# A change to a kernel

A Trainium2 kernel in Tile. Each change is traced through the code before it is run; then its result is given, and at the end why.

## The inputs

From the reference program:

~~~python
D_MODEL = 1024
BATCH = 1
SEQ = 2048
DEPTH = 1
DEC_BATCH = 8
DEC_SEQ = 1
PAST_LEN = 16384
PAGE_SIZE = 128
MIX_W = D_MODEL
GROUP_W = MIX_W // 2
RET_HEADS = 4
RET_DK = GROUP_W // RET_HEADS
RET_DV = GROUP_W // RET_HEADS
HG_HEADS = 4
HG_DK = GROUP_W // HG_HEADS
HG_DV = GROUP_W // HG_HEADS
N_IN_COLS = 8 * GROUP_W
CHUNK = 64
ROPE_BASE = 10000.0
NORM_EPS = 1e-6
kernel_name = "retention_hgrn2_parallel_heads_step"
_drawn_inputs = setup_inputs
def setup_inputs(seed: int = 0) -> dict:
    key = jax.random.key(seed)
    ks = jax.random.split(key, 12)
    f32 = jnp.float32
    return {
        "x_prompt": jax.random.normal(ks[0], (BATCH, SEQ, D_MODEL), f32),
        "x_sample": jax.random.normal(ks[1], (DEC_BATCH, DEC_SEQ, D_MODEL), f32),
        "state_ret": 0.3 * jax.random.normal(ks[2], (DEPTH, DEC_BATCH, RET_HEADS, RET_DK, RET_DV), f32),
        "state_hgrn": 0.3 * jax.random.normal(ks[3], (DEPTH, DEC_BATCH, HG_HEADS, HG_DK, HG_DV), f32),
        "norm_g": 1.0 + 0.01 * jax.random.normal(ks[4], (DEPTH, D_MODEL), f32),
        "w_in": jax.random.normal(ks[5], (DEPTH, D_MODEL, N_IN_COLS), f32) * D_MODEL ** -0.5,
        "ret_norm_g": 1.0 + 0.01 * jax.random.normal(ks[6], (DEPTH, GROUP_W), f32),
        "hg_norm_g": 1.0 + 0.01 * jax.random.normal(ks[7], (DEPTH, GROUP_W), f32),
        "hg_lb": 0.5 * jax.random.normal(ks[8], (DEPTH + 1, GROUP_W), f32),
        "w_out": jax.random.normal(ks[9], (DEPTH, 2 * GROUP_W, D_MODEL), f32) * (2 * GROUP_W) ** -0.5 * 0.5,
        "final_norm_g": 1.0 + 0.01 * jax.random.normal(ks[10], (D_MODEL,), f32),
    }
def setup_inputs(seed=0):
    import zlib
    import numpy as np
    out = dict(_drawn_inputs(seed))
    spreads = {}
    factors = {'norm_g': 11.37, 'ret_norm_g': 63.413, 'hg_norm_g': 62.221, 'final_norm_g': 33.311}
    for name, (base, spread) in spreads.items():
        noise = np.random.default_rng([zlib.crc32(name.encode()), seed]).standard_normal(out[name].shape)
        drawn = base * np.exp(spread * noise) if base else spread * noise
        out[name] = __import__('jax').numpy.asarray(drawn.astype(out[name].dtype))
    for name, factor in factors.items():
        out[name] = (out[name] * factor).astype(out[name].dtype)
    return out
~~~

## The kernel

This version passes the check below. Parts that the changes do not touch are left out, as marked.

~~~python
from contextlib import ExitStack
import numpy as np
import concourse.bass as bass
import concourse.tile as tile
from concourse import mybir
from concourse._compat import with_exitstack
from concourse.masks import make_identity
F32 = mybir.dt.float32
F32R = mybir.dt.float32r
U8 = mybir.dt.uint8
AF = mybir.ActivationFunctionType
ALU = mybir.AluOpType
# ... lines 13 to 18 left out
HALF = T // 2
# ... lines 20 to 34 left out
def step_kernel(ctx, tc, a, out):
# ... lines 36 to 40 left out
    wp = ctx.enter_context(tc.tile_pool(name="wp", bufs=3))
    rawp = ctx.enter_context(tc.tile_pool(name="rawp", bufs=6))
# ... lines 43 to 60 left out
    w_sums_dram = [
        {op: dr.tile([P, 4, GW], F32, tag=f"ws{n}{op}", name=f"ws{n}{op}") for op in ("T1", "T2", "T3", "T4")}
# ... lines 63 to 86 left out
    lbraw = packed("hg_lb").rearrange("p (h two) -> p h two", two=2)
# ... lines 88 to 99 left out
    def hi_lo(h, l, src):
        act.activation(h, src, AF.Copy)
        dve.tensor_tensor(l, src, h.bitcast(F32), op=ALU.subtract)
    def split(r, name):
        h = wp.tile([P, D], F32R, tag="wh", name=name + "h")
        l = wp.tile([P, D], F32R, tag="wl", name=name + "l")
        hi_lo(h, l, r)
# ... lines 107 to 124 left out
    def w_fetch():
        n = len(w_ready)
        w_raw[n] = rawp.tile([P, D], F32, tag="raw", name=f"wr{n}")
# ... lines 128 to 158 left out
        r = rawp.tile([P, 2, 512], F32, tag="raw", name=f"xr{blk}{kp}")
# ... lines 160 to 164 left out
    def x_split(blk, kp, r):
        xh, xl = x_cur[blk]
        kk = slice(2 * kp, 2 * kp + 2)
        hi_lo(xh[:, kk, :512], xl[:, kk, :512], r)
    V_ORDER = [4, 5, 6, 7, 2, 3, 0, 1]
    TOK = V_ORDER + [1, 2, 4, 5, 3, 6, 7, 0] + list(range(8))
    N_V = len(V_ORDER)
    vctx = ExitStack()
    vq = vctx.enter_context(tc.tile_pool(name="vq", bufs=1))
# ... lines 174 to 185 left out
    for op in ("T2", "T3", "T1", "B22", "T4"):
        Bop[op] = [vt.tile([P, 4, GW], F32R, tag=op + t, name=op + t) for t in "hl"]
    b12 = [[wp.tile([P, 2, GW], F32R, tag="w" + t, name=f"B12{t}{n}") for n in range(2)] for t in "hl"]
    def wv(op, k):
        if op == "B12":
            return [t[k // 2][:, k % 2] for t in b12]
        return [t[:, k] for t in Bop[op]]
    bank_n = [0]
    def bank(shape, name, at=None):
        if at is not None:
            return ((ps_pj, ps_lv, ps_o)[at]).tile(shape, F32, tag=("pj", "lv", "o")[at], name=name)
# ... lines 197 to 202 left out
        xr[i] = [rawp.tile([P, 4, 2 * P], F32, tag="raw", name=f"xr{i}{j}") for j in range(2)]
# ... lines 204 to 207 left out
            sraw[i] = [rawp.tile([P, 2, 4, P], F32, tag="raw", name=f"S{n}_{i}") for n in range(2)]
            for n, r in enumerate(sraw[i]):
                sp.dma_start(r, s_dram[p][n])
    def spooled(i):
        return i >= 2 * N_V or (i >= N_V and TOK[i] not in TOK[:2])
    def same(i):
        return 0 < i < len(TOK) and TOK[i] == TOK[i - 1]
    def slot(i):
        return (i - sum(same(n) for n in range(i + 1))) % 2
# ... lines 217 to 219 left out
        st[i, j] = [vq.tile([P, GW], F32, tag="xn", name=f"xn{c}{h}", bufs=2) for h in range(2)]
# ... lines 221 to 246 left out
    def tok_ops(i, held=None, mid=None):
        store = held.append if held is not None else lambda f: f()
        r0, r1 = xr[i]
        for j, r in enumerate((r0, r1)):
# ... lines 251 to 259 left out
            hi_lo(ablk[0][:, bb], ablk[1][:, bb], ra)
# ... lines 261 to 267 left out
        ta, tb = (rawp.tile([P, 2, 4, P], F32, tag="raw", name=f"S{n}_{i}") for n in range(2))
        s2, s3, s1, s4 = ta[:, 0], ta[:, 1], tb[:, 0], tb[:, 1]
        dve.tensor_tensor(s1, a21, a22, op=ALU.add)
        dve.tensor_tensor(s2, s1, a11, op=ALU.subtract)
        dve.tensor_tensor(s3, a11, a21, op=ALU.subtract)
        dve.tensor_tensor(s4, a12, s2, op=ALU.subtract)
# ... lines 274 to 292 left out
    PRODUCTS = [("A11", "B11"), ("A12", "B21"), ("S2", "T2"), ("S3", "T3"), ("S1", "T1"), ("S4", "B22"), ("A22", "T4")]
# ... lines 294 to 298 left out
    CHAIN = [("A11", "B11", "a"), ("A12", "B21", "b"), ("S2", "T2", "a"), ("S1", "T1", "c"),
             ("S3", "T3", "a"), ("S4", "B22", "c"), ("A22", "T4", "a")]
    CHAIN_LAST = [("A11", "B11", "a"), ("A12", "B21", "b"), ("S2", "T2", "a"), ("A22", "T4", "d"),
                  ("S3", "T3", "a"), ("S4", "B22", "e"), ("S1", "T1", "c")]
    def turn(dst, src, cs, name):
        x = src.rearrange("p (h two d) -> p h two d", two=2, d=64)
        y = dst.rearrange("p (h two d) -> p h two d", two=2, d=64)
        t1, t2 = (vq.tile([P, GW], F32, tag="xn", name=f"t{n}{name}", bufs=2) for n in range(2))
        u = t2.rearrange("p (h two d) -> p h two d", two=2, d=64)
# ... lines 308 to 319 left out
        rot[i] = vq.tile([P, 2, P], F32, tag="rot", name=f"rot{i}", bufs=2)
        sp.dma_start(rot[i], a["rot"][TOK[i]])
    rot = {}
    def v_pair(i, after):
        n_set = i // N_V
# ... lines 325 to 354 left out
        for n, (x, w, b) in enumerate(CHAIN_LAST if last else CHAIN):
            first = b not in banks
            if first:
                banks[b] = bank([P, GW], f"pv{i}{b}", 0 if b == "a" else 2 if b == "b" and n_set < 2 else 1)
            ps = banks[b]
            for k in range(4):
                three(ps, av(i, x, k), wv(w, k), first and k == 0, k == 3, not first)
                if k == 1:
                    for f in after.get(n - 0.5, ()):
                        f()
            if n == 0:
                keep("s1", ps)
            elif n == 1:
                emit(ca, 0, ps, "s1")
            elif n == 2:
                keep("u2", ps)
            elif last:
                if n == 4:
                    keep("u3", ps)
                    emit(ca + 1, 0, banks["d"], "u3")
                elif n == 5:
                    dve.tensor_tensor(box["u2"], box["u2"], ps, op=ALU.add)
                elif n == 6:
                    emit(ca + 1, 1, ps, "u3")
                    emit(ca, 1, ps, "u2")
            elif n == 3:
                keep("p5", ps)
            elif n == 4:
                emit(ca + 1, 1, ps, "p5")
            elif n == 5:
                emit(ca, 1, ps, "u2")
            else:
                emit(ca + 1, 0, ps, None)
            for f in after.get(n, ()):
                f()
    q_wait = []
    def q_flip():
        c, o = q_wait.pop(0)
        pt = ps_tr.tile([P, 4, P], F32, tag="tr", name=f"pqt{c}")
        for h in range(NH):
            pe.transpose(pt[:, h], o[:, h * P : (h + 1) * P], ident)
        t = vq.tile([P, GW], F32, tag="vo", name=f"qt{c}", bufs=3)
        act.activation(t, pt.rearrange("p a b -> p (a b)"), AF.Copy)
        sp.dma_start(qt_dram[c], t)
    x0r = {}
    def tok_load0(i, k0):
        tag = {0: "s1", 4: "u2", 2: "rv", 6: "vo"}[k0]
        r = vq.tile([P, GW], F32, tag=tag, name=f"x0r{i}{k0}", bufs=3 if tag == "vo" else 1)
        x0r[i, k0] = r.rearrange("p (k t) -> p k t", k=2)
        sp.dma_start(x0r[i, k0], a["x_t"][V_ORDER[i], :, k0 : k0 + 2])
    def x_split0(i, k):
        r = x0r[i, k - k % 2][:, k % 2].rearrange("p (o t) -> p o t", t=P)
        if k < 4:
            parts = [(*(t[:, 3 * i, k] for t in ablk), r[:, 0]), (*(t[:, k] for t in a21[i]), r[:, 1])]
        else:
            parts = [(*(t[:, 3 * i + 1 : 3 * i + 3, k % 4] for t in ablk), r)]
        for h, l, x in parts:
            act.activation(h, x, AF.Copy, scale=g_in[:, k : k + 1])
            dve.scalar_tensor_tensor(
                l, x, g_in[:, k : k + 1], h.bitcast(F32), op0=ALU.mult, op1=ALU.subtract
            )
    wr = {}
    def wv_load(k, cuts=1):
        pl, tag = {3: (wp, "wh"), 7: (wp, "wl")}.get(k, (rawp, "raw"))
        wr[k] = pl.tile([P, 2, GW], F32, tag=tag, name=f"wvr{k}")
        for j in range(cuts):
            n = 2 // cuts
            sp.dma_start(
                wr[k][:, j * n : (j + 1) * n],
                a["w_v"][k, :, j * n * GW : (j + 1) * n * GW].rearrange("p (g n) -> p g n", n=GW),
            )
    def wv_split(k):
        for ty in range(2):
            h, l = wv(f"B{k // 4 + 1}{ty + 1}", k % 4)
            hi_lo(h, l, wr[k][:, ty])
    def w_sums(r0, r1):
        b11, b12, b21, b22 = (r[:, g] if hasattr(r, "shape") else r[g] for r in (r0, r1) for g in range(2))
        dve.tensor_tensor(b11, b12, b11, op=ALU.subtract)
        dve.tensor_tensor(b12, b22, b12, op=ALU.subtract)
        dve.tensor_tensor(b22, b22, b11, op=ALU.subtract)
        dve.tensor_tensor(b21, b21, b22, op=ALU.subtract)
        return ("T2", b22), ("T3", b12), ("T1", b11), ("T4", b21)
    def wv_comb(k):
# ... lines 438 to 443 stand in the diff
                tags = (f"zh{j}", f"zl{j}") if k % 2 else ("rk", "rg")
                wr[kk] = [vq.tile([P, GW], F32, tag=t, name=f"wgr{n}{kk}{t}") for t in tags]
                for g, r in enumerate(wr[kk]):
                    sp.dma_start(r, a[f"w_{n}"][kk, :, g * GW : (g + 1) * GW])
            else:
                wr[kk] = rawp.tile([P, 2, GW], F32, tag="raw", name=f"wgr{n}{kk}")
                sp.dma_start(wr[kk].rearrange("p g n -> p (g n)"), a[f"w_{n}"][kk])
    pgd = {}
    def wg_decode(n, k):
        if n not in pgd:
            pgd[n] = ps_o.tile([P, 256], F32, tag="o", name=f"pgd{n}")
        for kk in (k, k + 4):
            halves = wr[kk] if isinstance(wr[kk], list) else [wr[kk][:, g] for g in range(2)]
            four(pgd[n], xs[:, kk], halves, kk == 0, kk == KT - 1)
    def wg_spool(n, k):
        for op, r in w_sums(wr[k], wr[k + 4]):
            sp.dma_start(w_sums_dram[n][op][:, k], r)
    def wg_decode_out(n):
        t, u = (vq.tile([NB, GW], F32, tag="vo", name=f"gd{n}{ty}", bufs=3) for ty in range(2))
        for ty, x in enumerate((t, u)):
            for m in range(2):
                j = 2 * ty + m
                act.activation(x[:, m * 256 : m * 256 + 256], pgd[n][32 * j : 32 * j + NB], AF.Copy)
        act.activation(u, u, AF.Silu)
        hd = NH * (n - 1)
        (act if n == 1 else sp).dma_start(dg_dram[hd : hd + NH].rearrange("u b d -> b u d"), u.rearrange("b (u d) -> b u d", d=P))
        r = vq.tile([NB, GW], F32, tag="rv", name=f"gdr{n}")
        rotd = vq.tile([NB, GW], F32, tag="rk", name=f"rotd{n}")[:, :P]
        sp.dma_start(rotd, a["rotd"])
        turn(r, t, rotd, f"d{n}")
        dec_rot[n] = r
    dec_rot = {}
    def wg_decode_turn(n):
        pt = ps_tr.tile([P, NH, NB], F32, tag="tr", name=f"pdr{n}")
        for h in range(NH):
            pe.transpose(pt[:, h], dec_rot[n][:, h * P : (h + 1) * P], ident[:NB, :NB])
        act.activation((None, dq, dk)[n][:, :NH], pt, AF.Copy)
    wg_raw = {}
    def wg_fetch(m, op):
        wg_raw[op] = []
        g_sums = w_sums_dram[m]
        if op not in g_sums:
            k0, c0 = 4 * (int(op[1]) - 1), GW * (int(op[2]) - 1)
        for n in range(2):
            if op in g_sums:
                kk = slice(2 * n, 2 * n + 2)
                r = Bop[op][1][:, kk].bitcast(F32)
                pool.dma_start(r, g_sums[op][:, kk])
            else:
                r = rawp.tile([P, 2, GW], F32, tag="raw", name=f"wg{m}{op}{n}")
                kk = slice(k0 + 2 * n, k0 + 2 * n + 2)
                sp.dma_start(r, a[f"w_{m}"][kk, :, c0 : c0 + GW].rearrange("k p n -> p k n"))
            wg_raw[op].append(r)
    def wg_split(op):
        h, l = Bop[op]
        for n, r in enumerate(wg_raw[op]):
            kk = slice(2 * n, 2 * n + 2)
            hi_lo(h[:, kk], l[:, kk], r)
    def decode_inputs():
        msd = sm.tile([NB, 2], F32, tag="msd", name="msd")
        for h in range(2):
            r = vq.tile([NB, GW], F32, tag="xn", name=f"xns{h}", bufs=2)
            sp.dma_start(r, a["x_sample"][:, h * GW : (h + 1) * GW])
            act.activation(r, r, AF.Square, accum_out=msd[:, h : h + 1])
        pool.tensor_tensor(msd[:, 0:1], msd[:, 0:1], msd[:, 1:2], op=ALU.add)
        rsqrt_mean(rsd[:, 1:2], msd[:, 0:1], D, EPS)
        pool.tensor_scalar(rsd[:, 0:1], rsd[:, 1:2], KSCALE, None, op0=ALU.mult)
    def four(ps, x, w, first, last):
        for j in range(4):
            ww = w[j // 2] if isinstance(w, list) else w[:, j // 2 * 512 : j // 2 * 512 + 512]
            pe.matmul(
                ps[32 * j : 32 * j + x.shape[1]], x, ww[:, j % 2 * 256 : j % 2 * 256 + 256], start=first, stop=last
            )
    pvd = []
    def decode_values(k):
        if not pvd:
            pvd.append(bank([P, 256], "pvd"))
        four(pvd[0], xs[:, k], wr[k].rearrange("p a b -> p (a b)"), k == 0, k == KT - 1)
    def decode_values_out():
        for ty in range(2):
            t = vq.tile([NB, GW], F32, tag="vo", name=f"vd{ty}", bufs=3)
            for n in range(2):
                j = 2 * ty + n
                act.activation(t[:, n * 256 : n * 256 + 256], pvd[0][32 * j : 32 * j + NB], AF.Copy)
            dve.tensor_scalar(t, t, rsd[:, ty : ty + 1], None, op0=ALU.mult)
            sp.dma_start(vd_dram[ty], t)
    def decode_spread():
        pt = ps_tr.tile([P, NB], F32, tag="tr", name="prsd")
        pe.transpose(pt, rsd[:, 1:2].to_broadcast([NB, P]), ident[:NB, :NB])
        rb = sm.tile([P, NB], F32, tag="rbd", name="rbd", bufs=1)
        act.activation(rb, pt, AF.Copy)
        dve.tensor_tensor(xs, xs, rb.unsqueeze(1).to_broadcast([P, KT, NB]), op=ALU.mult)
    def x_decode():
        xh1, xl1 = x_cur[1]
        hi_lo(xh1[:, :, 512:520], xl1[:, :, 512:520], xs)
    def plain_out(i, c, ty, ps):
        cc = 2 * V_ORDER[i] + c
        o = vq.tile([P, GW], F32, tag="vo", name=f"vp{cc}{ty}", bufs=3)
        act.activation(o, ps, AF.Copy, scale=rs_all[:, cc : cc + 1])
        v_out(0, cc, ty, o)
    def plain_k(i, ps, c, ty, k, first, last):
        three(ps, av(i, f"A{c + 1}{k // 4 + 1}", k % 4), wv(f"B{k // 4 + 1}{ty + 1}", k % 4), first, last)
    tok_load0(0, 0)
    wv_load(0, 2)
    tok_load0(0, 4)
    wv_load(4, 2)
    for k in (0, 4):
        x_split0(0, k)
        wv_split(k)
    wv_load(1)
    wv_load(5)
    for k in (1, 5):
        x_split0(0, k)
        wv_split(k)
    tok_load0(0, 2)
    tok_load0(0, 6)
    wv_load(2)
    wv_load(6)
    sp.dma_start(pk, a["pack"])
    dve.tensor_tensor(xs, xs, g_in.unsqueeze(2).to_broadcast([P, KT, NB]), op=ALU.mult)
    stats(0)
    wv_load(3)
    wv_load(7)
    for kk in (2, 3):
        for k in (kk, kk + 4):
            x_split0(0, k)
            wv_split(k)
    for k in (0, 4, 2, 6):
        tok_load0(1, k)
    stats(1)
    stats(2)
    decode_inputs()
    for k in range(KT):
        x_split0(1, k)
    pv0 = {(c, ty): bank([P, GW], f"pv0{c}{ty}") for c in range(2) for ty in range(2)}
    for kk in range(4):
        for k in (kk, kk + 4):
            for ty in range(2):
                for c in range(2):
                    plain_k(0, pv0[c, ty], c, ty, k, k == 0, k == KT - 1)
        if kk == 3:
            for k in range(KT):
                decode_values(k)
    for c in range(2):
        for ty in range(2):
            plain_out(0, c, ty, pv0[c, ty])
    wv_comb(0)
# ... lines 591 to 597 stand in the diff
            for k in range(KT):
                plain_k(1, ps, c, ty, k, k == 0, k == KT - 1)
            plain_out(1, c, ty, ps)
            if (c, ty) == (0, 0):
                spread(2)
                held = []
                stats_load(3, 0)
                stats_sum(3, 0)
                stats_load(3, 1)
                tok_ops(2, held, lambda: stats_sum(3, 1))
                stats_end(3)
                tok_load(3)
# ... lines 610 to 616 stand in the diff
    act.activation(lb1, lbd, AF.Sigmoid, scale=-1.0)
    dve.tensor_scalar(lb1, lb1, 0.5, None, op0=ALU.mult)
    dve.tensor_tensor(lb, lb, lb1, op=ALU.add)
    dve.tensor_scalar(lbd, lb1, -1.0, None, op0=ALU.mult)
    lm = vq.tile([P, GW], F32, tag="rv", name="lm")[:, : len(SMALL) * 16]
    sp.dma_start(lm, a["lmask"])
    dve.tensor_copy(lmask, lm)
    x_raw = {}
    rk, rb_of = {}, {}
    zz = {}
    def r_begin():
        for x, tag in (("kT", "zl0"), ("rA", "zh1"), ("rS", "zl1")):
            zz[x] = vq.tile([P, GW], F32, tag=tag, name=x)
    heads = [slice(h * P, (h + 1) * P) for h in range(NH)]
    def r_load(c, x):
        pl, tag = (rawp, "raw") if (c, x) == (2 * N_V - 1, "g") else (vq, "r" + x)
        rb_of[c, x] = pl.tile([P, GW], F32, tag=tag, name=f"r{x}{c}")
        src = qt_dram[c] if x == "q" else vg_dram["vg".index(x)][c // CH]["vg".index(x)][c % CH]
        sp.dma_start(rb_of[c, x], src)
    def r_flip(c):
        pt = ps_tr.tile([P, 4, P], F32, tag="tr", name=f"pkt{c}")
        for h, cc in enumerate(heads):
            pe.transpose(pt[:, h], rk[c][:, cc], ident)
        act.activation(zz["kT"], pt.rearrange("p a b -> p (a b)"), AF.Copy)
        for h, cc in enumerate(heads):
            act.activation(rk[c][:, cc], rk[c][:, cc], AF.Copy, scale=gkd[:, h : h + 1])
    def r_score(c):
        pa = ps_o.tile([P, 4, P], F32, tag="o", name=f"par{c}")
        for h, cc in enumerate(heads):
            pe.matmul(pa[:, h], zz["kT"][:, cc], rb_of[c, "q"][:, cc], start=True, stop=True)
        for h, cc in enumerate(heads):
            dve.scalar_tensor_tensor(zz["rA"][:, cc], pa[:, h], gk[:, h : h + 1], causal, op0=ALU.mult, op1=ALU.mult)
    def r_update(c):
        pu = ps_o.tile([P, 4, P], F32, tag="o", name=f"pur{c}")
        for h, cc in enumerate(heads):
            pe.matmul(pu[:, h], rk[c][:, cc], rb_of[c, "v"][:, cc], start=True, stop=True)
        rb_of[c, "u"] = pu
    def r_out(c):
        po = ps_o.tile([P, 4, P], F32, tag="o", name=f"por{c}")
        for h, cc in enumerate(heads):
            pe.matmul(po[:, h], zz["rA"][:, cc], rb_of[c, "v"][:, cc], start=True, stop=c == 0)
            if c:
                pe.matmul(po[:, h], rb_of[c, "q"][:, cc], zz["rS"][:, cc], start=False, stop=True)
        pu = rb_of[c, "u"]
        for h, cc in enumerate(heads):
            if c:
                dve.scalar_tensor_tensor(zz["rS"][:, cc], zz["rS"][:, cc], GAMMA[h] ** P, pu[:, h], op0=ALU.mult, op1=ALU.add)
            else:
                dve.tensor_copy(zz["rS"][:, cc], pu[:, h])
        if c < 2 * N_V - 1:
            o = vq.tile([P, GW], F32, tag="vo", name=f"obr{c}", bufs=3)
        else:
            o = rawp.tile([P, GW], F32, tag="raw", name=f"obr{c}")
        ms = sm.tile([P, 4], F32, tag="oms", name=f"omr{c}")
        for h, cc in enumerate(heads):
            act.activation(o[:, cc], po[:, h], AF.Square, scale=P ** -0.5, accum_out=ms[:, h : h + 1])
        pool.tensor_tensor(ms, ms, epsg, op=ALU.add)
        pool.tensor_tensor(ms, ms, mhalf[:, :4], op=ALU.pow)
        rb_of[c, "o"] = o, po, ms
        if c < 2 * N_V - 1:
            r_norm(c)
    def r_norm(c):
        o, po, ms = rb_of[c, "o"]
        for h, cc in enumerate(heads):
            dve.scalar_tensor_tensor(
                o[:, cc], po[:, h], ms[:, h : h + 1], rb_of[c, "g"][:, cc], op0=ALU.mult, op1=ALU.mult
            )
    def r_turn(c):
        o = rb_of[c, "o"][0]
        pt = ps_tr.tile([P, 4, P], F32, tag="tr", name=f"potr{c}")
        for h, cc in enumerate(heads):
            pe.transpose(pt[:, h], o[:, cc], ident)
        for h, cc in enumerate(heads):
            act.activation(o[:, cc], pt[:, h], AF.Copy, scale=ng[:, h : h + 1])
        pool.dma_start(
            o_dram[:NH, :, c * P : (c + 1) * P].rearrange("h d t -> d h t"), o.rearrange("p (h t) -> p h t", t=P)
        )
    def r_last():
        sf = rawp.tile([P, GW], F32, tag="raw", name="sf")
        for h, cc in enumerate(heads):
# ... lines 697 to 700 left out
    def r_steps(p):
        ca, cb = 2 * p, 2 * p - 1
        cb = min(cb, 2 * N_V - 1)
        at = {}
        def put(n, *f):
            at.setdefault(n, []).extend(f)
        if p == N_V:
# ... lines 708 to 721 left out
        if p < N_V:
# ... lines 723 to 726 left out
            put(5 if 0 < p < N_V - 1 else 4.5 + d, lambda: r_score(ca), lambda: r_update(ca))
            if p:
                put(6, lambda: r_out(ca), lambda: r_load(ca + 1, "q"), lambda: r_load(ca + 1, "v"))
        if p == N_V - 1:
            put(6, lambda: r_flip(ca + 1))
        return at
# ... lines 733 to 735 left out
        S = rawp.tile([P, NB, P], F32, tag="raw", name=f"dS{hd}")
        vb = rawp.tile([P, NB, P], F32, tag="raw", name=f"dv{hd}")
        sp.dma_start(S, (a["state_ret"], a["state_hgrn"])[ty][0, :, h].rearrange("b d v -> d b v"))
        sp.dma_start(vb, vd_dram[ty, :, h * P : (h + 1) * P].partition_broadcast(P))
        dec["l", hd] = (S, vb)
    def d_mul(hd, n):
        ty, h = divmod(hd, NH)
        S, vb = dec["l", hd]
        if n == 0:
            kd = dk[:, hd].unsqueeze(2).to_broadcast([P, NB, P])
            dve.tensor_tensor(vb, vb, kd, op=ALU.mult)
        elif ty == 1:
            fd = df[:, hd].unsqueeze(2).to_broadcast([P, NB, P])
            dve.tensor_tensor(S, S, fd, op=ALU.mult)
    def d_add(hd):
        ty, h = divmod(hd, NH)
        S, vb = dec["l", hd]
        if ty == 0:
            dve.scalar_tensor_tensor(S, S, GAMMA[h], vb, op0=ALU.mult, op1=ALU.add)
        else:
            dve.tensor_tensor(S, S, vb, op=ALU.add)
    def d_pad(ty):
        if ty:
            x = pools["up"].tile([P, NH, 32], F32, tag="dqp", name="dqp")
        else:
            x = sm.tile([P, NH, 32], F32, tag="old", name="dqr", bufs=1)
        dve.tensor_copy(x[:, :, 8:32], zero.unsqueeze(1).to_broadcast([P, NH, 24]))
        dve.tensor_copy(x[:, :, 0:8], dq[:, ty * NH : ty * NH + NH])
        dec["q", ty] = x
    def d_mm(hd):
        S, vb = dec["l", hd]
        ty, h = divmod(hd, NH)
        q = pool if ty else sp
        sp.dma_start(out[("new_ret_sample", "new_hgrn_sample")[ty]][0, :, h].rearrange("b d v -> d b v"), S)
        if ty:
            e = pools["tp"].tile([P, 512], F32, tag="tmp", name=f"de{hd}")
            pt = ps_o.tile([P, 256], F32, tag="o", name=f"pd{hd}")
        else:
            e = vq.tile([P, GW], F32, tag="xn", name=f"de{hd}", bufs=2)
            pt = ps_tr.tile([P, 256], F32, tag="tr", name=f"pd{hd}")
        four(pt, dec["q", ty][:, h], S.rearrange("p b d -> p (b d)"), True, True)
        act.activation(e[:, :256], pt, AF.Copy)
        for i in range(2):
            q.dma_start(d_dram[hd, i::2], e[i : i + 103 : 34, i * P : i * P + P])
    wo_dram = {t: dr.tile([P, n, D], F32, tag=f"wo_{t}", name=f"wo_{t}") for t, n in (("h", 4), ("l", 4), ("l1", 2))}
    wo_pre = {}
    def wo_part(n):
        return (n // 2 + 6 if n < 4 else n // 2 - 2), slice(n % 2 * GW, n % 2 * GW + GW)
    def wo_pre_load(n):
        k, cc = wo_part(n)
        wo_pre[n] = [vq.tile([P, GW], F32R, tag=f"z{t}{n % 2}", name=f"wop{t}{n}") for t in "hl"]
        sp.dma_start(wo_pre[n][1].bitcast(F32), a["w_out"][k * P : (k + 1) * P, cc])
    def wo_pre_split(n):
        h, l = wo_pre[n]
        hi_lo(h, l, l.bitcast(F32))
    def wo_pre_store(n):
        k, cc = wo_part(n)
        for t, x in zip("hl", wo_pre[n]):
            if n >= 4:
                sp.dma_start(wo_dram[t][:, k, cc], x.bitcast(F32))
            elif t == "l":
                sp.dma_start(wo_dram["l1"][:, k - 6, cc], x.bitcast(F32))
    n_tok = len(TOK)
    SPLIT_AT = 3
    for i in range(2, n_tok):
        after = {n: [] for n in range(7)}
        m, j = i // N_V + 1, i % N_V
        if N_V <= i < 2 * N_V:
            after[3.5 if i > N_V + 1 else 4.5 if i > N_V else 5.5] = [q_flip]
        if N_V < i <= 2 * N_V:
            after.setdefault(2.5 if i < N_V + 3 else 1.5 if i < 2 * N_V else 2, []).append(q_flip)
        if i in (N_V, 2 * N_V):
            after[4 if i == N_V else 1] += [lambda m=i // N_V: wg_decode_turn(m)]
        if i == 2 * N_V:
            r_begin()
        if i >= 2 * N_V:
            for n, f in r_steps(i - 2 * N_V).items():
                after.setdefault(n, []).extend(f)
        if same(i + 1):
            for op in ("S1", "S2", "S3", "S4"):
                sop[i + 1, op] = sop[i, op]
        elif i + 1 < n_tok:
# ... lines 818 to 824 stand in the diff
            after[4 + late // 2] += [lambda i=i, t=tied: t(lambda: s_split(i + 1, 1))]
        if i + 2 < n_tok and not same(i + 2):
            at = 5 if i % N_V > 2 else 2
            if same(i + 1):
                at = 6
            after[at] += [lambda i=i: tok_load(i + 2)]
        if i + 2 < N_V:
            after[1] += [lambda i=i: behind(lambda: stats_sum(i + 2, 0)), lambda i=i: stats_load(i + 2, 1)]
            after[4] += [lambda i=i: behind(lambda: stats_sum(i + 2, 1)), lambda i=i: stats_end(i + 2)]
            if i + 3 < N_V:
                after[5] += [lambda i=i: stats_load(i + 3, 0)]
        if N_V <= i + 1 < n_tok:
            after[4] += [lambda i=i: rot_load(i + 1)]
        if i == 2:
            after[3] += [lambda: behind(decode_values_out)]
            after[2] += [decode_spread]
        if m < 3:
            if 2 <= j < 6:
                if m == 1:
                    if j == 2:
                        after[1] = [lambda m=m: behind(lambda: wg_load(m, 0))] + after[1]
                    if j < 5:
                        after[5] += [lambda m=m, k=j - 1: behind(lambda: wg_load(m, k))]
                else:
                    after[0] += [lambda m=m, k=j - 2: wg_load(m, k)]
                after[6 if m == 1 else 4] += [lambda m=m, k=j - 2: wg_decode(m, k), lambda m=m, k=j - 2: wg_spool(m, k)]
            if j == 7:
                after[0] += [lambda m=m: behind(lambda: wg_decode_out(m))]
                for n, (_, op, _) in enumerate(CHAIN):
                    if m == 1 and op == "B11":
                        continue
                    at = {"B21": 0, "B22": 3}.get(op, n) if m == 1 else n
                    after[at] = [lambda m=m, op=op: wg_fetch(m, op)] + after[at]
            if j == 6 and m == 1:
                after[1] += [lambda m=m: behind(lambda: wg_fetch(m, "B11"))]
        if i >= N_V - 1 and j in (7, 0) and i < n_tok - 1:
            for n, (_, op, _) in enumerate(CHAIN):
                if (n + SPLIT_AT) // 7 == (j + 1) % N_V:
                    after.setdefault(3 if n == 6 else 0.5 if n == 5 else (n + SPLIT_AT) % 7, []).append(
                        lambda op=op: behind(lambda: wg_split(op))
                    )
        if i == 2 * N_V + 2:
            after[0] += [lambda: d_pad(0)]
        hd = i - 2 * N_V - 2
        if 0 <= hd < NH:
            if hd == 1:
                after[3] += [lambda: behind(lambda: d_load(1))]
            else:
                after[2] += [lambda hd=hd: d_load(hd)]
        if 0 < hd < NH:
            after[5] += [lambda hd=hd: behind(lambda: d_mul(hd, 0))]
            after[6] += [lambda hd=hd: behind(lambda: d_add(hd))]
        if hd == 1:
            after[1] += [lambda: behind(lambda: d_mul(0, 0))]
            after[2] += [lambda: behind(lambda: d_add(0))]
        if 0 < hd <= NH:
            after[1 if hd > 1 else 3] += [lambda hd=hd: d_mm(hd - 1)]
        if N_V <= i < 2 * N_V:
            for n in range(12):
                for f, d in ((lambda n: behind(lambda: wo_pre_load(n)), 0), (lambda n: behind(lambda: wo_pre_split(n)), 2), (lambda n: behind(lambda: wo_pre_store(n)), 4)):
                    g = 7 + 4 * n + d
                    if g // 7 == i - N_V:
                        after[g % 7] += [lambda f=f, n=n: f(n)]
        if i == n_tok - 1:
            after[0] += [w_load]
            after[0] += [lambda: x_alloc(0), lambda: x_raw.update({(0, kp): x_load(0, kp) for kp in range(4)})]
            for kp, at in enumerate((1.5, 2.5, 3.5, 7)):
                if at > 6:
                    continue
                after.setdefault(at, [])
                after[at] += [lambda kp=kp: behind(lambda: x_split(0, kp, x_raw[0, kp]))]
            after[4] += [w_fetch]
        v_pair(i, after)
    ectx = ExitStack()
    rctx = ExitStack()
    pools = {}
    def scan_pools():
        vctx.close()
        pools["ep"] = ectx.enter_context(tc.tile_pool(name="ep", bufs=1, side="right"))
        pools["vp"] = ctx.enter_context(tc.tile_pool(name="vp", bufs=12))
        pools["tp"] = ctx.enter_context(tc.tile_pool(name="tp", bufs=4))
        up = pools["up"] = rctx.enter_context(tc.tile_pool(name="up", bufs=1))
        pools["A"] = up.tile([P, CH, P], F32, tag="Ah", name="Ah")
        dve.memset(pools["A"], 0.0)
        pools["S"] = [up.tile([P, P], F32, tag=f"S{u}", name=f"S{u}") for u in range(NH)]
    SEGS = {
# ... lines 911 to 1052 left out
    def hgrn_rec(half, h, u):
# ... lines 1054 to 1062 left out
        def views(b):
            return (
                qt.rearrange("p (n two b) -> p n two b", two=2, b=b),
                k[:, :HALF].rearrange("p (n two b) -> p n two b", two=2, b=b),
            )
        def spans(li):
            if li == 0:
                return f[:, :HALF]
            at = HALF - (HALF >> (li - 1))
            return box["fp"][:, at : at + (HALF >> li)]
        def products():
            box["fp"] = pools["ep"].tile([P, HALF], F32, tag="fp", name=f"fp{name}")
            for li in range(len(LEVELS)):
                two = spans(li).rearrange("p (n two) -> p n two", two=2)
                dve.tensor_tensor(spans(li + 1), two[:, :, 0], two[:, :, 1], op=ALU.mult)
            box["dec"] = sm.tile([P, CH], F32, tag="dec", name=f"dec{name}")
            dve.tensor_copy(box["dec"], spans(len(LEVELS)))
        def update(li):
# ... lines 1081 to 1083 left out
            two = spans(li).rearrange("p (n two) -> p n two", two=2)
            dve.tensor_tensor(
                kv[:, :, 0, :], kv[:, :, 0, :], two[:, :, 1:2].to_broadcast([P, nb, b]), op=ALU.mult
            )
            dve.tensor_tensor(
                qv[:, :, 1, :], qv[:, :, 1, :], two[:, :, 0:1].to_broadcast([P, nb, b]), op=ALU.mult
# ... lines 1090 to 1099 left out
        def small(dst, li, ss=None):
            b = LEVELS[li]
            m = 32 // (2 * b)
            for c in range(CH):
                for i in range(4):
                    at = c * P + 32 * i
                    if ss is None:
                        kk = k[:, at : at + 32]
                        n0 = (c * 4 + i) * m
                        qq = views(b)[0][:, n0 : n0 + m, 1, :]
                    else:
                        kk = ss[:, 512 + at : 512 + at + 32]
                        qq = ss[:, at // 2 : at // 2 + 16]
                    pe.matmul(dst[32 * i : 32 * i + 32, c], kk, qq, start=True, stop=True)
        def put(src, li):
# ... lines 1115 to 1117 left out
            dve.copy_predicated(
                box["Ab"].rearrange("p c (n two b) -> p c n two b", two=2, b=b)[:, :, :, 1, :],
# ... lines 1120 to 1122 left out
        def scores0():
# ... lines 1124 to 1133 left out
            put(pa[:, :, 1].rearrange("p c (n two b) -> p c n two b", two=2, b=1)[:, :, :, 1, :], 0)
# ... lines 1135 to 1144 left out
        def scores3():
            pl = ps_lv.tile([P, CH // 2, 96], F32, tag="lv", name=f"pl{name}5")
            ss = box["kept"]
            for n in range(CH // 2):
                for g in range(4):
                    i, e = divmod(g, 2)
                    at = (2 * n + e) * P + 64 * i
                    pe.matmul(
                        pl[32 * g : 32 * g + 32, n, 0:32], ss[:, 512 + at : 512 + at + 32],
                        ss[:, at // 2 : at // 2 + 32], start=True, stop=True,
                    )
            for n in range(CH // 2):
                for g in range(4):
                    e, j = divmod(g, 2)
                    at = (2 * n + e) * P
                    pe.matmul(
                        pl[32 * g : 32 * g + 32, n, 32:96], k[:, at + 32 * j : at + 32 * j + 32],
                        qt[:, at + 64 : at + P], start=True, stop=True,
# ... lines 1163 to 1200 left out
        traw[k] = [rawp.tile([P, 2, GW], F32, tag="raw", name=f"wot{k}{n}") for n in range(3)]
# ... lines 1202 to 1205 left out
    def t_sum(k, n):
        ra, rb, t = traw[k]
        if n == 0:
            dve.tensor_tensor(t[:, 1], rb[:, 1], ra[:, 1], op=ALU.subtract)
        elif n == 1:
            dve.tensor_tensor(ra[:, 1], ra[:, 1], ra[:, 0], op=ALU.subtract)
        elif n == 2:
            dve.tensor_tensor(t[:, 0], rb[:, 1], ra[:, 1], op=ALU.subtract)
        else:
            dve.tensor_tensor(ra[:, 0], t[:, 0], rb[:, 0], op=ALU.subtract)
# ... lines 1216 to 1246 left out
        wd[k] = rawp.tile([P, D], F32, tag="raw", name=f"wd{k}")
        before = next(i for i in reversed(nc.cur_bb.bb.instructions) if i.engine == sp.engine)
# ... lines 1249 to 1271 left out
    for hd, at in zip(range(NH, 2 * NH), (5.1, 5.45, 6.1, 6.45)):
        steps = [d_load, lambda hd: d_mul(hd, 0), lambda hd: d_mul(hd, 1), d_add]
        for f, d in zip(steps, (0, 0.1, 0.17, 0.24)):
            side_at.append((at + d, lambda f=f, hd=hd: f(hd)))
    for k, at in enumerate((0.35, 1.35, 2.35, 4.35)):
        steps = [t_load_raw] + [lambda k, n=n: t_sum(k, n) for n in range(4)]
        steps += [t_spool, t_keep, t_store]
        for f, d in zip(steps, (0, 0.12, 0.18, 0.24, 0.3, 0.4, 0.42, 0.54)):
            side_at.append((at + d, lambda f=f, k=k: f(k)))
    side_at.sort(key=lambda t: t[0])
    def side_steps(i):
        return [(at - i, f) for at, f in side_at if i <= at < i + 1]
# ... lines 1284 to 1290 left out
    def merge(fill, *recs):
        rec = sorted((t for r in recs for t in r), key=lambda t: t[0])
        total = sum(w for w, _ in fill)
        at, n = 0.0, 0
        for w, s in fill:
            while n < len(rec) and rec[n][0] * total <= at:
# ... lines 1297 to 1299 left out
            at += w
# ... lines 1301 to 1331 left out
        raw = {}
# ... lines 1333 to 1340 left out
    def wo_steps(i):
# ... lines 1342 to 1344 left out
        raw = {}
# ... lines 1346 to 1349 left out
            raw[j] = rawp.tile([P, D], F32, tag="raw", name=f"wor{4 * i + j}")
            sp.dma_start(raw[j], a["w_out"][(4 * i + j) * P : (4 * i + j + 1) * P, :])
        def part(j):
# ... lines 1353 to 1355 left out
            if j < 2:
                dve.tensor_tensor(ol[:, j], r, oh[:, j].bitcast(F32), op=ALU.subtract)
# ... lines 1358 to 1365 left out
        oc_raw[c] = rawp.tile([P, 8, P], F32, tag="raw", name=f"or{c}")
# ... lines 1367 to 1379 left out
    levels, rest, late = [], [], []
    tail = r_steps(N_V)
    tail_f = [lambda n=n: [f() for f in tail[n]] for n in sorted(tail)]
    for i in range(len(order)):
        fill, u = unit(i)
        fill = place(fill, [(at, lambda f=f: behind(f)) for at, f in side_steps(i)])
        if i == 0:
# ... lines 1387 to 1403 left out
            r_norm(2 * N_V - 1)
            fill.insert(8, (0, tail_f.pop(0)))
        merge(fill, levels, late)
        late = rest
# ... lines 1408 to 1412 left out
    def topv(op, k):
        if op in ("T1", "T2"):
            return [t[k] for t in (t1 if op == "T1" else t2)]
        return [t[:, k] for t in Top[op]]
    def t4_load():
        for x, t in zip("hl", Top["T4"]):
            sp.dma_start(t.bitcast(F32), t_dram[x][:, 0])
    def t3_load():
        sp.dma_start(Top["T3"][1].bitcast(F32), t_dram["r"][:, 1])
    def t3_split(n):
        kk = slice(2 * n, 2 * n + 2)
        h, l = (t[:, kk] for t in Top["T3"])
        hi_lo(h, l, l.bitcast(F32))
# ... lines 1426 to 1430 left out
    def t2_split(n):
        hi_lo(t2[0][n], t2[1][n], t2[1][n].bitcast(F32))
    def y_load(x_src, n, name):
        y = rawp.tile([P, D], F32, tag="raw", name=f"y{name}")
# ... lines 1435 to 1483 left out
        oraw[i] = [rawp.tile([P, 8, P], F32, tag="raw", name=f"or{c}") for c in (2 * i, 2 * i + 1)]
# ... lines 1485 to 1495 left out
    def op_s12(i):
        a11, a12, a21, a22 = op_views(i)
        ta, tb = (rawp.tile([P, 2, 4, P], F32, tag="raw", name=f"oS{n}_{i}") for n in range(2))
        osum[i] = (ta, tb)
        dve.tensor_tensor(tb[:, 0], a21, a22, op=ALU.add)
        dve.tensor_tensor(ta[:, 0], tb[:, 0], a11, op=ALU.subtract)
    def op_s34(i):
        a11, a12, a21, a22 = op_views(i)
        ta, tb = osum[i]
        dve.tensor_tensor(ta[:, 1], a11, a21, op=ALU.subtract)
        dve.tensor_tensor(tb[:, 1], a12, ta[:, 0], op=ALU.subtract)
    def op_pair(i, src, n0, n1, pl=None):
# ... lines 1508 to 1510 left out
        else:
            h, l = (pl.tile([P, D], F32R, tag="q" + t, name=f"op{i}{n0}{t}", bufs=2) for t in "hl")
            hi_lo(h, l, src)
# ... lines 1514 to 1521 left out
    def op_a22(i):
        h, l = (pools["tp"].tile([P, GW], F32R, tag=t, name=f"op{i}A22{t}", bufs=2) for t in ("ks", "ob"))
        hi_lo(h, l, op_views(i)[3].rearrange("p a b -> p (a b)"))
# ... lines 1525 to 1559 left out
    def o_pair(i, after):
# ... lines 1561 to 1568 left out
        for step, n in enumerate((0, 1, 2, 4, 5, 3, 6) if last else (0, 1, 2, 4, 5, 6, 3)):
# ... lines 1570 to 1606 left out
            else:
                dve.tensor_tensor(xb[:, lo], xb[:, lo], ps, op=ALU.subtract)
# ... lines 1609 to 1616 left out
    Top["T4"] = [w[:, :, GW:] for w in wo[0]]
# ... lines 1618 to 1630 left out
    merge(fill, [(0.57 * at, f) for at, f in levels], [(0.57 * at, f) for at, f in late], [(0.55 + 0.5 * at, f) for at, f in rest])
# ... lines 1632 to 1634 left out
    for x in "hl":
        t1.append([
            pools["vp"].tile([P, GW], F32R, tag="v", name=f"oT1{x}{n}") if x == "h"
            else oe.tile([P, GW], F32R, tag=f"T1{x}{n}", name=f"oT1{x}{n}") for n in range(4)
# ... lines 1639 to 1642 left out
    Top["T3"] = [op.tile([P, 4, GW], F32R, tag="T3" + t, name="oT3" + t) for t in "hl"]
# ... lines 1644 to 1660 left out
        after = {}
# ... lines 1662 to 1751 left out
~~~

## The check

Each version is built for the chip and then run in the instruction-level simulator with its race detector on. The run must end, and the outputs must be finite and agree with the reference within bounds. A version can fail by a data race, a semaphore race, a deadlock, NaN or inf, wrong values, a read of memory that it has not written, or a refusal by the build. The simulator fills memory that was never written with NaN and refuses most reads of bytes that still belong to an earlier tile. Tile gives a tile its slot at its first write; tiles of one tag take their slots in the order in which the code first writes them, while other ready work may be reordered; a deadlock over slots is found when the kernel is built. The race detector takes semaphore waits and drains, with what follows from them, as order. Queue order serves between TensorE's matmuls and transposes, except in the row-tile case below; on another engine it does not order a compute instruction's write after an earlier compute instruction's read, whatever the distance. It also counts as data races, when nothing orders them, two engines on one PSUM bank and 32-partition quadrant, reads included; two matmuls from different row tiles of one tiling mode into one bank and quadrant; and two Pool instructions in which different Q7 cores both read or both write the same 16 partitions, the cores being counted from each operand's start partition. A wait on an engine's compute instruction covers its earlier compute instructions. Most reads of SBUF or PSUM bytes last written under another tensor's name are refused, padding included.

## Change 1, to the kernel above

~~~diff
--- before.py
+++ after.py
@@ -438,6 +438,19 @@
         for op, r in w_sums(wr[k], wr[k + 4]):
             h, l = wv(op, k)
             hi_lo(h, l, r)
+    def wv_comb_two(k):
+        b11, b12, b21, b22 = (r[:, g] for r in (wr[k], wr[k + 4]) for g in range(2))
+        dve.tensor_tensor(b11, b12, b11, op=ALU.subtract)
+        dve.tensor_tensor(b12, b22, b12, op=ALU.subtract)
+        dve.tensor_tensor(b22, b22, b11, op=ALU.subtract)
+        hi_lo(*wv("T2", k), b22)
+        def one():
+            hi_lo(*wv("T1", k), b11)
+        def two():
+            hi_lo(*wv("T3", k), b12)
+            dve.tensor_tensor(b21, b21, b22, op=ALU.subtract)
+            hi_lo(*wv("T4", k), b21)
+        return one, two
     def wg_load(n, k):
         for j, kk in enumerate((k, k + 4)):
             if n == 1 and (j or k % 2):
@@ -591,7 +604,7 @@
     wv_comb(1)
     tok_load(2)
     wv_comb(2)
-    wv_comb(3)
+    comb_t1, comb_t34 = wv_comb_two(3)
     for ty in (1, 0):
         for c in range(2):
             ps = bank([P, GW], f"pv1{c}{ty}")
@@ -610,7 +623,9 @@
                 for f in held:
                     f()
                 s_split(2, 0)
+                comb_t1()
     s_split(2, 1)
+    comb_t34()
     stats_load(4, 0)
     dve.tensor_tensor(lbd, lbraw[:, :, 0], lbraw[:, :, 1], op=ALU.subtract)
     act.activation(lb, lbd, AF.Sigmoid)
@@ -818,7 +833,7 @@
             if not spooled(i + 1):
                 after[1] += [lambda i=i: spread(i + 1)]
             tied = behind if i >= N_V - 1 else lambda f: f()
-            late = 2 if same(i) else 0
+            late = 2 if same(i) else 1 if i == 2 else 0
             after[2 + late] += [
                 lambda i=i, t=tied: t(lambda: tok_ops(i + 1)), lambda i=i, t=tied: t(lambda: s_split(i + 1, 0))
             ]
~~~

### Trace

1. The hunks in order.
   - Hunk 1 adds `wv_comb_two(k)`. It makes three in-place DVE subtractions on `wr[k]`, `wr[k + 4]`, the T2 split at once, and two closures for T1 and for T3/T4.
   - Hunk 2 replaces `wv_comb(3)` by `comb_t1, comb_t34 = wv_comb_two(3)`.
   - Hunk 3 calls `comb_t1()` after `s_split(2, 0)` in the (0, 0) branch, and `comb_t34()` after `s_split(2, 1)`.
   - Hunk 4 sets `late` to 1 for i == 2. `tok_ops(3)` and `s_split(3, 0)` move from after[2] to after[3]. `4 + late // 2` stays 4. This touches the order of first writes of tag "raw".

2. Algebra of hunk 1. `w_sums` gives b11' = b12-b11, b12' = b22-b12, b22' = b22-b11', b21' = b21-b22', and returns T2=b22', T3=b12', T1=b11', T4=b21'. The new code makes the first three in the same order with the same operands, and the fourth in `two()`. Between them `hi_lo` writes only h and l, so b22' is unchanged when `b21 - b22` runs. The values agree.

3. Views and closures. The comprehension yields wr3[:,0], wr3[:,1], wr7[:,0], wr7[:,1], each [P, GW]. `*wv("T2", 3)` unpacks two [P, GW] views of `Bop["T2"]`, in the order h, l that `hi_lo` takes. The views are bound at the call, so a later `wr[kk] =` in `wg_load` cannot redirect them. All operands are SBUF F32/F32R on ACT and DVE, with the same forms as `wv_comb`.

4. Do wr3 and wr7 live long enough? `{3: (wp, "wh"), 7: (wp, "wl")}` puts them outside "raw". Tag "wh" first writes run B12h0 (`wv_split(0)`), wvr3 and B12h1 (`wv_split(2)`), which is 3 tiles for bufs=3; "wl" is alike. The next printed user of these tags is `split`, whose callers are left out; `w_load` stands at the last token. `tok_load(2)`, S2 and `tok_load(3)` take raw slots from k = 0, 1, 2, whose combinations are already issued. The longer life of wr3/wr7 blocks none of them.

5. Earlier readers of wr3/wr7 are `wv_split(3)`, `wv_split(7)` and `decode_values(3)`, `(7)` on PE. All precede the in-place subtractions in code, and Tile orders that write after read with semaphores.

6. Are the T operands complete before use? Pair 1 goes through `plain_k`, which asks only for B11..B22. The first use of T1, T2, T3 or T4 is `v_pair(2)`. `comb_t1()` runs once, for (0, 0), with ty order (1, 0), c = 0. `comb_t34()` runs after that loop. Both stand before `for i in range(2, n_tok)`. Index 3 of every T operand is therefore written under its own tile's name before it is read.

7. Hunk 4, i = 2. `same(2)` is false (6 against 5) and `same(3)` is false (7 against 6). `at = 5 if i % N_V > 2 else 2` gives 2, so `tok_load(4)` sits in after[2]. Before the change, after[2] ran `tok_ops(3)` first and `tok_load(4)` next. Now `tok_load(4)` comes first and `tok_ops(3)` follows in after[3]. Does "raw" with 6 slots bear this?

8. The count of raw.
   - On entry to i = 2: xr2 (released by `tok_ops(2)`), S2 (released by the two s_splits), and xr3 live, 2.
   - after[1]: `wg_load(1, 0)`, where j=0, k=0 takes the raw branch, gives wgr 1; kk=4 goes to vq "rk", "rg". Total 3.
   - after[2]: xr4, 2. Total 5.
   - after[3]: S3 needs 2. `s1` writes tb, the sixth tile. `s2` writes ta, a seventh, while a11, a21 and a12 are still to be read by s3 and s4.

   The lines that form those views are left out; if they are views of xr3, both tiles are live. In the old order the peak was 3 + 2 = 5, then xr3 left before xr4 came. So ta must wait for a release.

9. Which tile can be released without S3? xr4 cannot: its reader `tok_ops(4)` needs S4, which follows S3 in the tag order. wgr can: its readers are `wg_decode(1, 0)` and `wg_spool(1, 0)` at after[6]. Neither is inside `behind`, neither first-writes a raw tile, and neither reads anything of token 3. They are later in code than `tok_ops(3)`, but other ready work may be reordered past a first write that waits for a slot. `wg_decode` needs xs (`decode_spread`, after[2]), wr[0], wr[4] and a bank of `ps_o`. `wg_spool` then needs four DVE subtractions and DMAs to DRAM. After them wgr leaves, ta gets its slot, and s2, s3, s4 follow.

10. Is there a path from those back to S3? Pair 2's products read A and S operands of token 2, and none of token 3. Bank "b" (`ps_o`) is emptied by `emit(ca, 0, ps, "s1")` at n = 1. One doubtful path remains: `behind(decode_values_out)` now stands in after[3] after `tok_ops(3)`, and it frees pvd and first-writes two "vo" tiles. If `behind` hung it on the blocked DVE or ACT work, and if pvd sat in `ps_o` with no other free bank, pgd would wait and the circle would close. The body of `behind` and the banks' rotation are left out, so this stays open. If `behind` ties work to products already issued on PE, no circle exists.

11. `s_split(3, 1)` at after[4] still follows `s_split(3, 0)` at after[3]. Pair 3 reads its operands at i = 3, later in code. The A blocks written by `tok_ops(3)` land after pair 1's readers, under Tile's dependencies. `stats_sum(4, 1)` and `rot_load` do not use raw. For i = 3, `tok_load(5)` is at 5 and `tok_ops(4)` at 2, the former order, so the excess is confined to i = 2.

12. Weighing. The arithmetic, names and lifetimes of hunks 1 to 3 close. The only fault candidate is a slot deadlock at build from the swapped raw order, seven tiles wanted for six slots. The printed lines leave an escape, because `wg_decode`/`wg_spool` of k = 0 can run early and release wgr. The riskiest new access is the first write of `ta` in `tok_ops(3)`, and `wg_spool(1, 0)` outside `behind` is what closes it. The forecast is a pass, with deadlock as the clear second.

Verdict before the run: it passes the check (chance of passing: 58 in 100).

### Result

The version deadlocked.

~~~text
DeadlockException: Deadlock detected!
Tile rot10_2132 (needed by I-2133, InstDMACopy from kernel.py::321) is waiting for a slot of tag 'rot' of pool 'vq' (bufs=2); all of that tag's slots are held by rot8_1783, rot9_1949.
Tile S0_3_880 (needed by I-884, InstTensorTensor from kernel.py::272) is waiting for a slot of tag 'raw' of pool 'rawp' (bufs=6); all of that tag's slots are held by S1_3_881, wgr10_810, xr30_712, xr31_713, xr40_842, xr41_843.
Tile xn60_942 (needed by I-944, InstDMACopy from kernel.py::222) is waiting for a slot of tag 'xn' of pool 'vq' (bufs=2); all of that tag's slots are held by xn50_824, xn51_825.
If the tiles on a line above must be live at the same time, raise bufs= for their tag or give some of them another tag.
  line 1762, in kernel: with tile.TileContext(nc) as tc, tc.manual_schedule(engines={mybir.EngineType.PE}):
~~~

## Trying a fix

Step 8 found this fault: `S0_3_880`, its `ta`, waits at line 272 on tag 'raw', whose 6 slots hold `S1_3_881`, `wgr10_810`, `xr30_712`, `xr31_713`, `xr40_842` and `xr41_843`. Step 9's release of `wgr10_810` did not come. The repair must put `tok_load(4)` behind `tok_ops(3)`.

~~~diff
--- before.py
+++ after.py
@@ -840,5 +840,5 @@
             after[4 + late // 2] += [lambda i=i, t=tied: t(lambda: s_split(i + 1, 1))]
         if i + 2 < n_tok and not same(i + 2):
-            at = 5 if i % N_V > 2 else 2
+            at = 5 if i % N_V > 2 else 3 if i == 2 else 2
             if same(i + 1):
                 at = 6
~~~

In after[3] the list now runs `tok_ops(3)`, `s_split(3, 0)`, `tok_load(4)`. Tag "raw" then needs 2 for token 3, 1 for `wgr10` and 2 for S3, five in all; token 4 takes its slots as token 3 leaves, again five. Later tokens keep their order. The remaining risk is `behind(decode_values_out)`, which still follows `tok_ops(3)` with a left-out body of `behind`, or a race that the deadlock hid. A pass is likely. Chance of passing: 85 in 100.

The patched version passed the check.

The patched version passed, so restoring the order of first writes closes the stall, and no fault hid behind it; it was not run on a chip. It cures the fault for the check and gives up `tok_load(4)` one product earlier. "must put `tok_load(4)` behind `tok_ops(3)`" is too strong: the message also offers a larger `bufs`. The try's "again five" is the count once token 3 has left; before that, the first tile of token 4 can take the sixth slot. That token 3's tiles leave after `tok_ops(3)` rests in part on left-out lines; the passing build agrees with it. No run tested hunks 1 to 3 alone.

## Why change 1 failed

The rule that decides the case is that tiles of one tag are first written in code order, so a load placed ahead of a sum takes its slots ahead of it. The order came from two separate positions, `late` and `at`, of which the change moved one. Before the change both calls stood in after[2], with `tok_ops` first, and token 3 could finish and free its tiles while token 4 waited.

On a chip. The build stops while the instructions are being ordered, so no program exists and nothing reaches a chip.

The trace in hindsight. Step 9 went wrong. It let `wgr` leave early because "other ready work may be reordered past a first write that waits for a slot". It never showed that `wg_decode(1, 0)`, placed by `after[6 if m == 1 else 4]`, would be ready while work from after[3] was stalled. It is PE work placed behind pair 2's whole chain, PE is under `tc.manual_schedule`, and the release also needs those of `wg_spool`'s subtractions and stores that use `wgr`. Which edge kept them from running is not shown. The message also lists waits on 'xn' and 'rot'. The deadlock did not return once the 'raw' order was restored, with those two tags left alone, but the printed lines do not show how they hang on the 'raw' wait.

Step 10 looked for a path back and left one open, and step 12 still forecast a pass on that escape. The count of seven made the slot release the thing to prove.

Step 8 named `s2` as the writer of `ta`; the message names line 272, which is `dve.tensor_tensor(s3, a11, a21, op=ALU.subtract)` and writes the same tile. Step 8 was loose on the old order: after 3 + 2 = 5 one slot is free, so the first xr4 tile can come before xr3 leaves, and only the second has to wait.

Step 10's suspicion, over `behind(decode_values_out)`, is neither confirmed nor ruled out. That line stands unchanged in the patched version, but there `tok_ops(3)` does not stall ahead of it.

To carry over. When a change delays one user of a shared tag past another tile's load, recount the live tiles in the new first-write order. If the count exceeds `bufs`, expect a deadlock unless a release is shown that does not itself hang on the waiting write, whether through data, through slots or through an order that an engine must keep. A release placed later in code is enough if that is shown.
